# Forward pass of a two-block hybrid-mixer transformer

A Trainium2 kernel in Tile, and a series of changes to it. Each change is traced through the code, then its result is given.

The residual stream stays in eight SBUF tiles `self.x`, with features on partitions and 512 tokens along the free dimension. `wload` fetches each matmul weight by DMA and splits it into a high and a low part, and `mm3` forms each product with such a weight by three matmuls accumulated in PSUM, whose eight banks are shared by the tags `mm` (3), `S` (2), `T` (2) and `o` (1). A sink then moves each finished group's PSUM tile out on the vector or scalar engine. Norms are generators queued in `self.pend`: `start` issues the squares, `tick` issues a further step between matmul groups, and `flush` finishes what is still pending before its result is needed. Dependences between tile accesses set the semaphores, and each tile waits for a slot of its tag.

## The inputs

The reference program's inputs, by name, type and shape:

~~~text
x: float32 [1, 512, 1024]
p: float32 [2, 1, 512, 256]
positions: int32 [1, 512]
in_norm_g: float32 [2, 1024]
w_in: float32 [2, 1024, 2824]
b_in: float32 [2, 2824]
mlstm_f_bias: float32 [2, 4]
mlstm_conv_w: float32 [2, 4, 512]
mlstm_conv_b: float32 [2, 512]
mlstm_norm_g: float32 [2, 256]
hgrn_lb_logits: float32 [2, 256]
hgrn_norm_g: float32 [2, 256]
swa_q_norm_g: float32 [2, 64]
swa_k_norm_g: float32 [2, 64]
swa_sinks: float32 [2, 8]
w_out: float32 [2, 1024, 1024]
mlp_norm_g: float32 [2, 1024]
w_up: float32 [2, 1024, 4096]
w_down: float32 [2, 4096, 1024]
ple_norm_g: float32 [2, 1024]
w_ple_gate: float32 [2, 1024, 1024]
w_ple_proj: float32 [2, 256, 1024]
ple_post_norm_g: float32 [2, 1024]
c_2: float32 [1, 1024]
w_mod_2: float32 [2, 1024, 6144]
b_mod_2: float32 [2, 6144]
g_attn_2: float32 [2, 1024]
w_in_2: float32 [2, 1024, 3078]
diff_lambda_2: float32 [2, 4, 32]
subln_g_2: float32 [2, 64]
forget_bias_2: float32 [2, 6]
w_out_2: float32 [2, 1024, 1024]
g_mlp_2: float32 [2, 1024]
w_up_2: float32 [2, 1024, 5632]
conv_w_2: float32 [2, 3, 2816]
conv_b_2: float32 [2, 2816]
w_down_2: float32 [2, 2816, 1024]
g_final_2: float32 [1024]
~~~

## The kernel

This version passes the check below. Parts that the changes do not touch are left out, as marked.

~~~python
import math
from contextlib import ExitStack, contextmanager
import numpy as np
import concourse.bass as bass
import concourse.tile as tile
from concourse import mybir
F32 = mybir.dt.float32
F32R = mybir.dt.float32r
BF16 = mybir.dt.bfloat16
I32 = mybir.dt.int32
AF = mybir.ActivationFunctionType
ALU = mybir.AluOpType
AX = mybir.AxisListType
PSUM = bass.MemoryType.PSUM
DRAM = bass.MemoryType.DRAM
P = 128
S = 512
NT = S // P
D = 1024
NF = D // P
DEPTH = 2
EPS = 1e-6
SUB_EPS = 1e-5
BIG = -1.0e30
HSLOT = 1056
FULL = (slice(0, S),)
HALVES = (slice(0, S // 2), slice(S // 2, S))
N_TOK1 = (256, 256, 256, 264, 256, 256, 256)
O_SWA, O_MV, O_HI, O_MO, O_HG = 0, 768, 1032, 1288, 1544
NB1 = sum(N_TOK1)
ROW1G = 256 + 256 + 64 + 64 + 8
SWA_ORDER = (0, 4, 1, 5, 2, 6, 3, 7)
# ... lines 33 to 37 left out
def _rows(ap, shape):
    return ap.broadcast_to(shape)
class Builder:
    def __init__(self, ctx, tc, d, out, cfg=None):
        self.tc, self.nc, self.d, self.out = tc, tc.nc, d, out
        self.cfg = cfg or {}
        nc = self.nc
        pool = lambda n, **k: ctx.enter_context(tc.tile_pool(name=n, bufs=1, **k))
        self.cp, self.gp, self.wp, self.sp = pool("cp"), pool("gp"), pool("wp"), pool("sp")
        self.pp, self.dp = pool("pp", space=PSUM), pool("dp", space=DRAM)
        cp = self.cp
        self.sets = ("A", "B")
        self.nmm, self.banks = 0, ("mm",)
        self.pend, self.pause = [], self.cfg.get("pause", (9000, 15000))
        self.x = []
        for i in range(NF):
            t = cp.tile([P, S], F32, name=f"x{i}")
            nc.sync.dma_start(t, d["xT"][:, i * S:(i + 1) * S])
            self.x.append(t)
        self.ident = cp.tile([P, P], F32, name="ident")
        nc.gpsimd.dma_start(self.ident, d["c_ident"])
        self.ones = cp.tile([P, P], F32, name="ones")
        nc.vector.memset(self.ones, 1.0)
        self.R1 = cp.tile([P, S], F32, name="R1")
        self.rt1 = cp.tile([P, NT], F32, name="rt1")
        self.mod = [cp.tile([P, 48], F32, name=f"mod{l}") for l in range(DEPTH)]
        self.v1 = [self.load_vec(cp, "vec1", l, [P, 32], f"vec1_{l}", eng=nc.scalar) for l in range(DEPTH)]
    def pool(self, name):
        return self.tc.tile_pool(name=name, bufs=1, reuse_waits="tile")
    def slot(self, which, dt=F32):
        return self.gp.tile([P, S], dt, name="slot" + which, tag=which, bufs=16)
    @contextmanager
    def wide(self):
        self.banks = ("mm", "S", "T")
        yield
        self.banks = ("mm",)
    def mm(self):
        self.nmm += 1
        return self.ps(self.banks[self.nmm % len(self.banks)])
    def tmp(self):
        return self.sp.tile([P, S], F32, name="tmp", tag="tmp", bufs=4)
    def ps(self, tag, shape=(P, S), name=None):
        bufs = {'mm': 3, 'S': 2, 'T': 2, 'o': 1}[tag]
        return self.pp.tile(list(shape), F32, name=name or "ps_" + tag, tag="ps_" + tag, bufs=bufs)
    def rsqrt(self, pool, out, src, scale, eps, n, name, part=P):
        nc = self.nc
        v = pool.tile([P, n], F32, name=name + "_v", tag="rs_v%d" % n, bufs=2)[:part]
        t = pool.tile([P, n], F32, name=name + "_t", tag="rs_t%d" % n, bufs=2)[:part]
        nc.vector.tensor_scalar(v, src, scale, eps, ALU.mult, ALU.add)
        oi = out.bitcast(I32)
        nc.vector.tensor_scalar(oi, v.bitcast(I32), 1, None, ALU.arith_shift_right)
        nc.vector.tensor_scalar(oi, oi, -1, 0x5F3759DF, ALU.mult, ALU.add)
        for _ in range(3):
            nc.vector.tensor_tensor(t, out, out, ALU.mult)
            nc.vector.scalar_tensor_tensor(t, t, -0.5, v, ALU.mult, ALU.mult)
            nc.vector.scalar_tensor_tensor(out, t, 1.5, out, ALU.add, ALU.mult)
    def split(self, hi, lo, src, eng=None):
        nc = self.nc
        nc.scalar.copy(hi, src)
        nc.vector.tensor_tensor(lo, src, hi.bitcast(F32), ALU.subtract)
    def wload(self, name, idx, n, pool=None, parts=2):
        nc, wp = self.nc, self.wp
        hs, step = [], n // parts
        if pool is not None:
            mt = [self.mtile(pool) for _ in range(-(-n // S))]
        with self.tc.high_priority():
            for j in range(parts):
                raw = wp.tile([P, HSLOT], F32, name="wr", tag="wr", bufs=3)[:, :step]
                nc.sync.dma_start(raw, self.d[name][idx][:, j * step:(j + 1) * step])
                if pool is None:
                    hi = wp.tile([P, HSLOT], F32R, name="wh", tag="wh", bufs=4)[:, :step]
                    lo = wp.tile([P, HSLOT], F32R, name="wl", tag="wl", bufs=4)[:, :step]
                    self.split(hi, lo, raw)
                    hs.append((hi, lo))
                    continue
                o = j * step
                while o < (j + 1) * step:
                    c = min(S - o % S, (j + 1) * step - o)
                    u = slice(o % S, o % S + c)
                    self.split(*(t[:, u] for t in mt[o // S]), raw[:, o - j * step:o - j * step + c])
                    o += c
        if pool is None:
            return lambda o, c: tuple(t[:, o % step:o % step + c] for t in hs[o // step])
        return lambda o, c: tuple(t[:, o % S:o % S + c] for t in mt[o // S])
    def mtile(self, pool):
        return (pool.tile([P, S], F32R, name="m_h", tag="m_h", bufs=self.nm),
                pool.tile([P, S], F32R, name="m_l", tag="m_l", bufs=self.nm))
    def mm3(self, out, prs):
        nc = self.nc
        n = len(prs)
        for i, (ah, al, bh, bl) in enumerate(prs):
            nc.tensor.matmul(out, ah, bh, start=i == 0, stop=False)
            nc.tensor.matmul(out, ah, bl, start=False, stop=False)
            nc.tensor.matmul(out, al, bh, start=False, stop=i == n - 1)
    def feat_group(self, w, kt, ng, act, sink, m0=0, parts=FULL):
        for sl in parts:
            for m in range(ng):
                pt = self.mm()[:, :sl.stop - sl.start]
                self.mm3(pt, [w((m * kt + k) * P, P) + (act[k][0][:, sl], act[k][1][:, sl]) for k in range(kt)])
                self.tick(3 * kt * (sl.stop - sl.start))
                sink(m0 + m, pt, sl)
    def tok_group(self, w, kt, c, act, sink, ts=range(NT)):
        for t in ts:
            pt = self.mm()[:, :c]
            tt = slice(t * P, t * P + P)
            self.mm3(pt, [(act[k][0][:, tt], act[k][1][:, tt]) + w(k * c, c) for k in range(kt)])
            self.tick(3 * kt * c)
            sink(t, pt)
    def start(self, steps):
        self.flush(1)
        next(steps)
        self.pend.append([steps, 0.0, self.pause[0]])
    def tick(self, work):
        if self.pend:
            self.pend[0][1] += work
            if self.pend[0][1] >= self.pend[0][2]:
                self.step()
    def step(self):
        self.pend[0][1:] = 0.0, self.pause[1]
        try:
            next(self.pend[0][0])
        except StopIteration:
            self.pend.pop(0)
    def flush(self, left=0):
        while len(self.pend) > left:
            self.step()
    def norm_stats(self, xs, sl, R, rt):
        nc = self.nc
        half = lambda tag, bufs: self.sp.tile([P, S // 2], F32, name=tag, tag=tag, bufs=bufs)
        acc = half("n_acc", 2)
        ts = range(sl.start // P, sl.stop // P)
        for i, x in enumerate(xs):
            if i == 0:
                nc.scalar.activation(acc, x[:, sl], AF.Square)
                continue
            sq = self.tmp()[:, 0:S // 2]
            nc.scalar.activation(sq, x[:, sl], AF.Square)
            nc.vector.tensor_tensor(acc, sq, acc, ALU.add)
        yield
        pt = self.ps("mm")
        for u in range(2):
            nc.tensor.matmul(pt[:, u:u + 1], acc[:, u * P:u * P + P], self.ones[:, 0:1], start=True, stop=True)
        rv, gp = rt[:, ts[0]:ts[-1] + 1], nc.gpsimd
        v, y = [self.sp.tile([P, 2], F32, name=n, tag=n, bufs=2) for n in ("n_v", "n_y")]
        nc.vector.tensor_scalar(v, pt[:, 0:2], 1.0 / D, EPS, ALU.mult, ALU.add)
        ri = rv.bitcast(I32)
        nc.vector.tensor_scalar(ri, v.bitcast(I32), 1, None, ALU.arith_shift_right)
        nc.vector.tensor_scalar(ri, ri, -1, 0x5F3759DF, ALU.mult, ALU.add)
        for _ in range(3):
            gp.tensor_tensor(y, rv, rv, ALU.mult)
            gp.tensor_tensor(y, y, v, ALU.mult)
            gp.tensor_scalar(y, y, -0.5, 1.5, ALU.mult, ALU.add)
            gp.tensor_tensor(rv, y, rv, ALU.mult)
        dg = half("n_dg", 1)
        for u, t in enumerate(ts):
            nc.scalar.activation(dg[:, u * P:u * P + P], self.ident, AF.Copy, scale=rt[:, t:t + 1])
        yield
        pr = self.ps("mm")
        nc.tensor.matmul(pr[:, 0:S // 2], self.ones, dg, start=True, stop=True)
        nc.scalar.copy(R[:, sl], pr[:, 0:S // 2])
    def load_vec(self, pool, name, idx, shape, tag, bufs=1, dt=F32, bc=None, eng=None):
        t = pool.tile(shape, dt, name=tag, tag=tag, bufs=bufs)
        src = self.d[name] if idx is None else self.d[name][idx]
        if bc:
            src = src.partition_broadcast(bc)
        (eng or self.nc.gpsimd).dma_start(t, src)
        return t
    def hsplit(self, act, g, sl):
        nc = self.nc
        for i in range(NF):
            h, l = act[i][0][:, sl], act[i][1][:, sl]
            nc.scalar.activation(h, self.x[i][:, sl], AF.Copy, scale=g[:, i:i + 1])
            nc.vector.scalar_tensor_tensor(l, self.x[i][:, sl], g[:, i:i + 1], h.bitcast(F32), ALU.mult, ALU.subtract)
    def pairs(self, sets):
        return [(self.slot(w, F32R), self.slot(w, F32R)) for w in sets]
    def pre_scaled(self, g, sets, R, rt):
        st = {}
        def half(sl):
            if not st:
                st["act"] = self.pairs(sets)
            self.hsplit(st["act"], g, sl)
            yield from self.norm_stats(self.x, sl, R, rt)
        half.st = st
        return half
    def pre_normed(self, g, shift, sets):
        st, nc = {}, self.nc
        def half(sl):
            if not st:
                st["act"] = self.pairs(sets)
            yield from self.norm_stats(self.x, sl, self.R1, self.rt1)
            for i in range(NF):
                h, l = st["act"][i][0][:, sl], st["act"][i][1][:, sl]
                t = self.tmp()[:, sl]
                nc.vector.scalar_tensor_tensor(t, self.x[i][:, sl], g[:, i:i + 1], self.R1[:, sl], ALU.mult, ALU.mult)
                nc.scalar.activation(h, t, AF.Identity, bias=shift[:, i:i + 1])
                nc.vector.scalar_tensor_tensor(l, t, shift[:, i:i + 1], h.bitcast(F32), ALU.add, ALU.subtract)
        half.st = st
        return half
    def block1_consts(self, pool):
        nc, d = self.nc, self.d
        self.c_swam = self.load_vec(pool, "c_swam", None, [P, 256], "c_swam")
        self.c_lvl = self.load_vec(pool, "c_lvl", None, [P, 7 * 64], "c_lvl", dt=I32)
    def rope1(self, pool):
        nc = self.nc
        pos = pool.tile([P, NT], I32, name="pos")
        nc.gpsimd.dma_start(pos, self.d["posT"])
        inv = pool.tile([P, 8], F32, name="inv")
        nc.gpsimd.dma_start(inv, self.d["c_inv"].partition_broadcast(P))
        pf = pool.tile([P, NT], F32, name="pf")
        nc.vector.tensor_copy(pf, pos)
        ang = pool.tile([P, NT, 8], F32, name="ang")
# ... lines 249 to 251 left out
        k = pool.tile([P, NT * 8], F32, name="rk")
        r = pool.tile([P, NT * 8], F32, name="rr")
# ... lines 254 to 265 left out
        rc = pool.tile([P, NT * 8], F32, name="rc")
        gt = pool.tile([P, NT * 8], F32, name="rg")
# ... lines 268 to 272 left out
        self.cc = pool.tile([P, NT, 16], F32, name="cc")
        self.ss = pool.tile([P, NT, 16], F32, name="ss")
# ... lines 275 to 280 left out
    def pre_in1(self, l):
        X, _ = self.sets if l == 0 else self.sets[::-1]
        return self.pre_scaled(self.v1[l][:, 0:8], (X,) * NF, self.R1, self.rt1)
    def block1_layer(self, l, nxt):
# ... lines 285 to 290 left out
        _, Y = self.sets
# ... lines 292 to 299 left out
    def mixers1(self, l, mp, act, nxt):
        nc = self.nc
        X, Y = self.sets
# ... lines 303 to 306 left out
        def bias(off, n):
            t = mp.tile([P, 264], F32, name="brow", tag="brow", bufs=2)[:, :n]
            nc.gpsimd.dma_start(t, self.d["row1"][l, off:off + n].partition_broadcast(P))
            return t
        def tok_sink(off, n, dst):
            b = bias(off, n)
            return lambda t, pt: nc.vector.scalar_tensor_tensor(dst(t), pt, rt[:, t:t + 1], b, ALU.mult, ALU.add)
        yf = {}
        def feat_sink(base):
            def sink(m, pt, sl):
                j = base + m
                if j < 4:
                    t = self.slot(Y)
                    y = t
                else:
                    t = mp.tile([P, S + 4], F32, name=f"yf{j}")
                    y = t[:, 4:S + 4]
                nc.vector.tensor_tensor(y, pt, R, ALU.mult)
                nc.scalar.activation(y, y, AF.Identity, bias=fv[:, j:j + 1])
                yf[j] = t
            return sink
        def feat(g):
            self.feat_group(self.wload("w_f1", l * 4 + g, 8 * 256), 8, 2, act, feat_sink(2 * g))
        ysw = [mp.tile([P, 768], F32, name=f"ysw{t}") for t in range(NT)]
        snk = [tok_sink(g * 256, 256, lambda t, g=g: ysw[t][:, g * 256:g * 256 + 256]) for g in range(2)]
        ws = [self.wload("w_t1", l * 3 + g, 8 * 256) for g in range(2)]
        for left, ts in ((1, (0, 1)), (0, (2, 3))):
            for g in range(2):
                def sink(t, pt):
                    self.flush(left)
                    snk[g](t, pt)
                self.tok_group(ws[g], 8, 256, act, sink, ts)
        self.tok_group(self.wload("w_t1", l * 3 + 2, 8 * 256), 8, 256, act,
                       tok_sink(512, 256, lambda t: ysw[t][:, 512:768]))
        if l == 0:
            self.rope1(self.c1)
        with self.pool(f"sw{l}") as sp:
            self.swa(l, mp, sp, ysw, row)
        feat(0)
        feat(1)
        yhi = [mp.tile([P, 256], F32, name=f"yhi{t}") for t in range(NT)]
# ... lines 348 to 351 left out
        gm = [mp.tile([P, 256], F32, name=f"gm{t}") for t in range(NT)]
        gg = [mp.tile([P, 256], F32, name=f"gg{t}") for t in range(NT)]
        yv = [mp.tile([P, 4, 66], F32, name=f"yv{t}") for t in range(NT)]
        yg = [mp.tile([P, 8], F32, name=f"yg{t}") for t in range(NT)]
        w = self.wload("w_mv1", l, 8 * 264)
        bmv = bias(O_MV, 264)
        def mv_sink(t, pt):
            h3 = lambda ap: ap.rearrange("p (h e) -> p h e", e=64)
            nc.vector.scalar_tensor_tensor(yv[t][:, :, 0:64], h3(pt[:, 0:256]), rt[:, t:t + 1], h3(bmv[:, 0:256]),
                                           ALU.mult, ALU.add)
            nc.gpsimd.memset(yv[t][:, :, 64:66], 1.0)
            nc.vector.scalar_tensor_tensor(yg[t], pt[:, 256:264], rt[:, t:t + 1], bmv[:, 256:264], ALU.mult, ALU.add)
# ... lines 364 to 379 left out
            def gate_sink(t, pt, b=b, dst=dst, silu=silu):
                z = dst[t]
                nc.vector.scalar_tensor_tensor(z, pt, rt[:, t:t + 1], b, ALU.mult, ALU.add)
                th = self.tmp()[:, 0:256]
                nc.scalar.activation(th, z, AF.Tanh, scale=0.5)
                if silu:
                    nc.vector.scalar_tensor_tensor(th, th, 1.0, z, ALU.add, ALU.mult)
                    nc.vector.tensor_tensor(z, th, gh[:, 256:512], ALU.mult)
                else:
                    nc.vector.scalar_tensor_tensor(z, th, 1.0, gh[:, 0:256], ALU.add, ALU.mult)
# ... lines 390 to 407 left out
    def to_feat(self, which, src, tag="T"):
        nc = self.nc
        pt = self.ps(tag)
        for t in range(NT):
            nc.tensor.transpose(pt[:, t * P:t * P + P], src[t], self.ident)
        h, lo = self.slot(which, F32R), self.slot(which, F32R)
        self.split(h, lo, pt)
        return h, lo
    def swa(self, l, mp, sp, ysw, row):
# ... lines 417 to 419 left out
        gqk = sp.tile([P, 64], F32, name="gqk")
        nc.vector.tensor_tensor(gqk, gq, gk, ALU.mult)
        nc.vector.tensor_copy(gqk[:, 0:16], gk[:, 0:16])
        ssq = sp.tile([P, NT * 10], F32, name="sw_ssq")
# ... lines 424 to 429 left out
        rr = sp.tile([P, NT * 10], F32, name="sw_r")
        self.rsqrt(sp, rr, ssq, 1.0 / 64, EPS, NT * 10, "sw")
        rq8 = sp.tile([P, NT * 10], F32, name="sw_r8")
        nc.vector.tensor_scalar(rq8, rr, 0.125, None, ALU.mult)
        for t in range(NT):
# ... lines 435 to 441 left out
            a = sp.tile([P, 10, 16], F32, name="sw_a", tag="sw_a", bufs=2)
            b = sp.tile([P, 10, 16], F32, name="sw_b", tag="sw_b", bufs=2)
# ... lines 444 to 456 left out
        for t in range(NT):
# ... lines 458 to 461 left out
            mx = sp.tile([P, 8], F32, name="sw_mx", tag="sw_mx", bufs=2)
            es = sp.tile([P, 8], F32, name="sw_es", tag="sw_es", bufs=2)
            den = sp.tile([P, 8], F32, name="sw_den", tag="sw_den", bufs=2)
            r8 = rq8[:, t * 10:t * 10 + 8]
            po = self.ps("o")
            for j in range(8):
# ... lines 468 to 470 left out
                s = sp.tile([P, 256], F32, name="sw_s", tag="sw_s", bufs=4)[:, :w]
# ... lines 472 to 480 left out
                if j % 2 == 1:
                    pT = sp.tile([P, S], F32, name="sw_pT", tag="sw_pT", bufs=2)
# ... lines 483 to 495 left out
    def hgrn(self, l, mp, yf, yhi):
        nc = self.nc
        X, Y = self.sets
        sp = mp
        if l > 0:
            lg = self.load_vec(sp, "lb1", None, [P, 4], "lb1")
            lt = sp.tile([P, 16], F32, name="lb_t")
# ... lines 503 to 516 left out
        one = sp.tile([P, 1], F32, name="hg_one")
        nc.vector.memset(one, 1.0)
        q_, k_, G_, qG, kt_, eE = [], [], [], [], [], []
        for i in range(2):
# ... lines 521 to 525 left out
            G = self.slot(Y)
# ... lines 527 to 544 left out
            ee = sp.tile([P, NT], F32, name=f"hg_ee{i}")
# ... lines 546 to 557 left out
            kt = sp.tile([P, 3 * P], F32, name=f"hg_kt{i}")
            nc.scalar.copy(kt, pt[:, 0:3 * P])
            q_.append(q); k_.append(k); G_.append(G); qG.append(qg); kt_.append(kt); eE.append(ee)
        st = [[None] + [sp.tile([P, P], F32, name=f"hg_st{i}{c}") for c in range(3)] for i in range(2)]
# ... lines 562 to 575 left out
        A = [self.slot(Y) for h in range(4)]
# ... lines 577 to 648 left out
        ssq = sp.tile([P, 16], F32, name="hg_ssq")
# ... lines 650 to 653 left out
        r = sp.tile([P, 16], F32, name="hg_r")
        self.rsqrt(sp, r, ssq, 1.0 / 64, EPS, 16, "hg")
        self.hgo = oS, r
    def hgrn_out(self, gg):
        oS, r = self.hgo
        for t in range(NT):
            for h in range(4):
                g, o = gg[t][:, h * 64:h * 64 + 64], (t % 2) * 256 + h * 64
                self.nc.vector.scalar_tensor_tensor(g, oS[t // 2][:, o:o + 64], r[:, t * 4 + h:t * 4 + h + 1], g,
                                                    ALU.mult, ALU.mult)
    def mlstm(self, l, mp, sp, yf, yv, yg, fv, fb):
        nc = self.nc
        X, Y = self.sets
# ... lines 667 to 671 left out
        one = sp.tile([4, 1], F32, name="ml_one")
        nc.vector.memset(one, 1.0)
        f, e = [sp.tile([P, S], F32, name="ml_W", tag="ml_W", bufs=2)[0:4, :] for _ in range(2)]
        a, M = [sp.tile([P, S], F32, name=n, tag=n, bufs=1)[0:4, :] for n in ("ml_P0", "ml_Md")]
# ... lines 676 to 687 left out
        md = self.dp.tile([1, 4 * S], F32, name=f"ml_md{l}")
# ... lines 689 to 694 left out
        ac = sp.tile([P, 32], F32, name="ml_ac")
        nc.vector.tensor_copy(ac, pc[:, 0:32])
        guard = sp.tile([P, 16], F32, name="ml_gd")
        nc.scalar.activation(guard, ac[:, 16:32], AF.Exp)
        cw, cb = fv[:, 8:24], fv[:, 24:28]
        cw2 = sp.tile([P, 16], F32, name="ml_cw")
        cb2 = sp.tile([P, 4], F32, name="ml_cb")
# ... lines 702 to 706 left out
        for i in (0, 2, 1, 3):
            y = yf[4 + i]
            nc.vector.memset(y[:, 0:4], 0.0)
            z = sp.tile([P, S], F32, name="ml_W", tag="ml_W", bufs=2)
# ... lines 711 to 714 left out
            th = sp.tile([P, S], F32, name="ml_W", tag="ml_W", bufs=2)
# ... lines 716 to 720 left out
        nS = sp.tile([P, NT, 4, 66], F32, name="ml_nS")
        self.mlo = nS, guard
        yield
        for h in range(4):
# ... lines 725 to 729 left out
            Md = sp.tile([P, NT, P], F32, name="ml_Md", tag="ml_Md", bufs=1)
            nc.gpsimd.affine_select(Md, Mb.rearrange("p (c t) -> p c t", t=P), [[0, NT], [1, P]], ALU.is_ge, 1.0e30,
                                    base=0, channel_multiplier=-1)
            for j in range(NT):
# ... lines 734 to 737 left out
                W = sp.tile([P, S], F32, name="ml_W", tag="ml_W", bufs=2)[:, :w]
# ... lines 739 to 742 left out
                Pj = sp.tile([P, w], F32, name=f"ml_P{j}", tag=f"ml_P{j}", bufs=1)
# ... lines 744 to 752 left out
    def mlstm_out(self, mp, sp, gm):
# ... lines 754 to 756 left out
        r = sp.tile([P, 16], F32, name="ml_r")
# ... lines 758 to 760 left out
        ssq = sp.tile([P, 16], F32, name="ml_ssq")
# ... lines 762 to 767 left out
        rs = sp.tile([P, 16], F32, name="ml_rs")
# ... lines 769 to 775 left out
    def mlp1(self, l, fp, act, nxt):
        nc, d = self.nc, self.d
        X, Y = self.sets
        vec = self.v1[l]
        self.nm = 8
        acts = {}
        def up(c):
            out = []
            def sink(m, pt, sl):
                r = self.tmp()
                nc.scalar.activation(r, pt, AF.Relu)
                nc.vector.tensor_tensor(r, r, r, ALU.mult)
                h, lo = self.mtile(fp)
                self.split(h, lo, r)
                out.append((h, lo))
            for g in range(2):
                self.feat_group(self.wload("w_up1", l * 16 + c * 2 + g, 8 * 256), 8, 2, act, sink)
            acts[c] = out
        self.silu_c(fp)
        yt = lambda: fp.tile([P, S], F32, name="yacc", tag="yacc", bufs=NF)
        yacc = [yt() for m in range(NF)]
        R2 = self.R1
        R = fp.tile([P, S], F32, name="g_R")
        rt = fp.tile([P, NT], F32, name="g_rt")
        pre = self.pre_scaled(vec[:, 16:24], (X,) * NF, R, rt)
        def down(c):
            def sink(m, pt, sl):
                if c == 0:
                    nc.scalar.copy(yacc[m], pt)
                else:
                    nc.vector.tensor_tensor(yacc[m][:, sl], yacc[m][:, sl], pt, ALU.add)
                if c == 7:
                    nc.vector.tensor_tensor(yacc[m][:, sl], yacc[m][:, sl], R2[:, sl], ALU.mult)
                    nc.vector.tensor_tensor(self.x[m][:, sl], self.x[m][:, sl], yacc[m][:, sl], ALU.add)
            ws = [self.wload("w_dn1", l * 16 + c * 2 + g, 4 * 512) for g in range(2)]
            for sl in HALVES if c == 7 else FULL:
                for g in range(2):
                    self.feat_group(ws[g], 4, 4, acts[c], sink, 4 * g, (sl,))
                if c == 7:
                    self.start(pre(sl))
        up(0)
        self.flush()
        nc.scalar.activation(R2, R2, AF.Square)
        for c in range(1, 8):
            up(c)
# ... lines 821 to 823 left out
        for k in range(2):
            raw = self.tmp()
            nc.gpsimd.dma_start(raw, d["pT"][l][:, k * S:k * S + S])
            h, lo = self.mtile(fp)
            self.split(h, lo, raw)
            pe.append((h, lo))
        self.mod_part(l, fp, 42, 48)
        self.mod_done(l, fp)
        down(7)
        act, ee = pre.st["act"], yacc
        Re = R2
        gh = vec[:, 24:32]
        nc.vector.tensor_scalar(gh, gh, 0.5, None, ALU.mult)
        def enorm(sl):
            yield from self.norm_stats(ee, sl, Re, rt)
            for m in range(NF):
                nc.vector.scalar_tensor_tensor(ee[m][:, sl], ee[m][:, sl], gh[:, m:m + 1], Re[:, sl], ALU.mult, ALU.mult)
        def gsink(m, pt, sl):
            z = self.tmp()[:, sl]
            nc.vector.tensor_tensor(z, pt, R[:, sl], ALU.mult)
            nc.scalar.activation(z, z, AF.Tanh, scale=0.5)
            nc.vector.scalar_tensor_tensor(ee[m][:, sl], z, 1.0, ee[m][:, sl], ALU.add, ALU.mult)
            nc.vector.tensor_tensor(self.x[m][:, sl], self.x[m][:, sl], ee[m][:, sl], ALU.add)
        w = self.wload("w_pp1", l, 2 * 1024)
        for sl in HALVES:
            self.feat_group(w, 2, 8, pe, lambda m, pt, sl: nc.scalar.copy(ee[m][:, sl], pt), 0, (sl,))
            self.start(enorm(sl))
        ws = [self.wload("w_pg1", l * 4 + g, 8 * 256, fp if g >= 2 else None) for g in range(4)]
        self.flush(1)
        for sl in HALVES:
            for g in range(4):
                if g == 1:
                    self.flush(0 if sl.start else 1)
                self.feat_group(ws[g], 8, 2, act, gsink, 2 * g, (sl,))
                if g == 3 and not sl.start:
                    self.flush()
            if nxt:
                self.start(nxt(sl))
    def mod_done(self, l, pool):
        nc, mod = self.nc, self.mod[l]
        vec = self.load_vec(pool, "vec2", l, [P, 64], "vec2")
        nc.vector.tensor_tensor(mod, mod, vec[:, 16:64], ALU.add)
        nc.vector.scalar_tensor_tensor(mod[:, 8:16], mod[:, 8:16], 1.0, vec[:, 0:8], ALU.add, ALU.mult)
        nc.vector.scalar_tensor_tensor(mod[:, 32:40], mod[:, 32:40], 1.0, vec[:, 8:16], ALU.add, ALU.mult)
        nc.vector.tensor_scalar(mod[:, 40:48], mod[:, 40:48], 0.5, None, ALU.mult)
    def silu_c(self, pool):
        nc = self.nc
        self.sc = self.load_vec(pool, "c_row", None, [P, D], "sc", bc=P)
        th = pool.tile([P, D], F32, name="sc_th", tag="wm", bufs=2)
        nc.scalar.activation(th, self.sc, AF.Tanh, scale=0.5)
        nc.vector.scalar_tensor_tensor(self.sc, th, 1.0, self.sc, ALU.add, ALU.mult)
        nc.vector.tensor_scalar(self.sc, self.sc, 0.5, None, ALU.mult)
    def mod_part(self, l, pool, j0, j1):
        nc = self.nc
        for j in range(j0, j1):
            w = pool.tile([P, D], F32, name="wm", tag="wm", bufs=2)
            nc.sync.dma_start(w, self.d["w_mod"][l][:, j * D:j * D + D])
            nc.vector.tensor_tensor_reduce(w, w, self.sc, 1.0, 0.0, ALU.mult, ALU.add, accum_out=self.mod[l][:, j:j + 1])
    def block2_consts(self, pool):
        nc = self.nc
        lv = lambda n, w: self.load_vec(pool, n, None, [P, w], n)
        self.c_caus = lv("c_caus", S)
        self.c_dil = lv("c_dil", S)
        self.ra = lv("c_ropea", NT * 64)
        self.rb = lv("c_ropeb", NT * 128)
        self.identb = pool.tile([P, P], BF16, name="identb")
        nc.scalar.copy(self.identb, self.ident)
        self.trib = pool.tile([P, P], BF16, name="trib")
        nc.scalar.copy(self.trib, self.c_caus[:, 3 * P:])
    def pre_in2(self, l):
        return self.pre_normed(self.mod[l][:, 8:16], self.mod[l][:, 0:8], ("A",) * NF)
    def block2_layer(self, l, pre, nxt):
        mid = self.pre_normed(self.mod[l][:, 32:40], self.mod[l][:, 24:32], ("A",) * 6 + ("B",) * 2)
        with self.pool(f"b2m{l}") as mp:
            self.mixers2(l, mp, pre.st["act"], mid)
        if self.cfg.get("stop") == ("mix2", l):
            return
        with self.pool(f"b2f{l}") as fp, self.wide():
            self.mlp2(l, fp, mid.st["act"], nxt)
    def rope_group(self, mp, pt, t, tab, half, nh):
        nc = self.nc
        w = nh * 2 * half
        a = mp.tile([P, 256], F32, name="rp_a", tag="rp_a", bufs=6)[:, :w]
        b = mp.tile([P, 256], F32, name="rp_b", tag="rp_b", bufs=2)[:, :w]
# ... lines 908 to 915 left out
        return a
    def rope_proj(self, mp, w, act, tab, half, dst):
        nc = self.nc
        a = {}
        def sink(t, pt):
            a[t] = self.rope_group(mp, pt, t, tab, half, 128 // half)
        self.tok_group(w, 8, 256, act, sink)
        for f in range(2):
            tp = self.ps("mm")
            for t in range(NT):
                nc.tensor.transpose(tp[:, t * P:t * P + P], a[t][:, f * P:f * P + P], self.ident)
            nc.scalar.copy(dst[f], tp)
    def softmax_block(self, mp, q, k, t, in1, scale, tri=False, row=None):
# ... lines 929 to 935 left out
        s = mp.tile([P, S], F32, name="at_s", tag="at_s", bufs=5)[:, :w]
        st = mp.tile([P, 2], F32, name="at_st", tag="at_st", bufs=8)
# ... lines 938 to 941 left out
    def pv(self, mp, s, t, po, v):
        nc = self.nc
        w = (t + 1) * P
        tp = self.ps("T")
        for c in range(t + 1):
            nc.tensor.transpose(tp[:, c * P:c * P + P], s[:, c * P:c * P + P], self.ident)
        pT = mp.tile([P, S], F32, name="at_pT", tag="at_pT", bufs=3)[:, :w]
        nc.scalar.copy(pT, tp[:, :w])
        for c in range(t + 1):
            nc.tensor.matmul(po, pT[:, c * P:c * P + P], v(c), start=c == 0, stop=c == t)
    def mixers2(self, l, mp, act, nxt):
        nc = self.nc
        X, Y = "A", "B"
# ... lines 955 to 958 left out
        qk = [self.slot(Y) for m in range(6)]
        ws = [self.wload("w_c2", l * 3 + g, 8 * 256) for g in range(2)]
        qk_sink = lambda m, pt, sl: nc.scalar.copy(qk[m][:, sl], pt)
        for left, sl in zip((1, 0), HALVES):
            self.flush(left)
            for g in range(2):
                self.feat_group(ws[g], 8, 2, act, qk_sink, 2 * g, (sl,))
        self.feat_group(self.wload("w_c2", l * 3 + 2, 8 * 256), 8, 2, act, qk_sink, 4)
        yc = [mp.tile([P, 390], F32, name=f"yc{t}") for t in range(NT)]
        w = self.wload("w_cv2", l, 8 * 390, parts=4)
        self.tok_group(w, 8, 390, act, lambda t, pt: nc.scalar.copy(yc[t], pt))
        pf = self.ps("o")
        for t in range(NT):
            nc.tensor.transpose(pf[0:6, t * P:t * P + P], yc[t][:, 384:390], self.ident)
        f = mp.tile([6, S], F32, name="fg_f")
        e = mp.tile([6, S], F32, name="fg_e")
        one = mp.tile([6, 1], F32, name="fg_one")
# ... lines 976 to 983 left out
        fd = self.dp.tile([1, 6 * S], F32, name=f"fg_d{l}")
        nc.gpsimd.dma_start(fd.rearrange("o (h s) -> (o h) s", h=6), f)
        for t in reversed(range(NT)):
            po = self.ps("o")
            den = mp.tile([P, 6], F32, name="at_den", tag="at_den", bufs=2)
            for h in range(6):
                fbt = mp.tile([P, S], F32, name="fg_b", tag="fg_b", bufs=3)
# ... lines 991 to 994 left out
                nc.vector.reciprocal(den[:, h:h + 1], dn)
                self.pv(mp, s, t, po[:, h * 64:h * 64 + 64], lambda c: yc[c][:, h * 64:h * 64 + 64])
            nc.vector.tensor_tensor(yc[t][:, 0:384].rearrange("p (h e) -> p h e", e=64),
                                    po[:, 0:384].rearrange("p (h e) -> p h e", e=64),
                                    den.unsqueeze(2).broadcast_to([P, 6, 64]), ALU.mult)
        qkb = [self.slot(Y) for m in range(6)]
        for g in range(3):
            w = self.wload("w_b2", l * 3 + g, 8 * 256)
            self.rope_proj(mp, w, act, self.rb, 32, qkb[2 * g:2 * g + 2])
        yb = [mp.tile([P, 384], F32, name=f"yb{t}") for t in range(NT)]
        w = self.wload("w_bv2", l, 8 * 384, parts=4)
        self.tok_group(w, 8, 384, act, lambda t, pt: nc.scalar.copy(yb[t], pt))
        for t in reversed(range(NT)):
            po = self.ps("o")
            den = mp.tile([P, 6], F32, name="at_den", tag="at_den", bufs=2)
            for h in range(6):
# ... lines 1011 to 1013 left out
                nc.vector.reciprocal(den[:, h:h + 1], dn)
                self.pv(mp, s, t, po[:, h * 64:h * 64 + 64], lambda c: yb[c][:, h * 64:h * 64 + 64])
            nc.vector.tensor_tensor(yb[t].rearrange("p (h e) -> p h e", e=64),
                                    po[:, 0:384].rearrange("p (h e) -> p h e", e=64),
# ... lines 1018 to 1022 left out
        ya = [mp.tile([P, 256], F32, name=f"ya{t}") for t in range(NT)]
# ... lines 1024 to 1027 left out
        lam = mp.tile([P, 4], F32, name="lam")
        junk = mp.tile([P, 32], F32, name="lam_j")
# ... lines 1030 to 1036 left out
        def attend(t):
            po = self.ps("o")
            den = mp.tile([P, 4], F32, name="df_den", tag="df_den", bufs=2)
            for h in range(4):
# ... lines 1041 to 1046 left out
                c = mp.tile([P, 1], F32, name="df_c", tag="df_c", bufs=4)
# ... lines 1048 to 1057 left out
            ssq = mp.tile([P, 4], F32, name="df_ssq", tag="df_ssq", bufs=2)
            nc.vector.tensor_reduce(ssq, sq, AX.X, ALU.add)
            r = mp.tile([P, 4], F32, name="df_r", tag="df_r", bufs=2)
# ... lines 1061 to 1065 left out
        wo = None
        def sink(m, pt, sl):
            nc.vector.scalar_tensor_tensor(self.x[m][:, sl], pt, mod[:, 16 + m:17 + m], self.x[m][:, sl],
                                           ALU.mult, ALU.add)
        for sl in HALVES:
# ... lines 1071 to 1078 left out
            for i in range(2):
                pt = self.ps("T")[:, 0:S // 2]
                for u, t in enumerate(ts):
                    nc.tensor.transpose(pt[:, u * P:u * P + P], yo[t][:, i * P:i * P + P], self.ident)
                self.split(aa[i][0][:, sl], aa[i][1][:, sl], pt)
            self.feat_group(wo, 2, 8, aa, sink, 0, (sl,))
            self.start(nxt(sl))
    def mlp2(self, l, fp, act, nxt):
        nc = self.nc
        mod = self.mod[l]
        self.nm = 12
        cv = self.load_vec(fp, "conv2", l, [P, 4 * NF2], "conv2")
        acts = {}
        offs = np.cumsum((0,) + CH2)
        chunk = [c for c in range(len(CH2)) for _ in range(CH2[c])]
        def up1(j, w, parts):
            cw = cv[:, 4 * j:4 * j + 4]
            gp = fp.tile([P, S + 2], F32, name="c_g", tag="c_g", bufs=2)
            z = self.tmp()
            h, lo = self.mtile(fp)
            nc.gpsimd.memset(gp[:, 0:2], 0.0)
            def sink(m, pt, sl):
                a, b = sl.start, sl.stop
                zz = z[:, sl]
                if m == 0:
                    nc.scalar.copy(gp[:, a + 2:b + 2], pt)
                    nc.vector.tensor_scalar(zz, gp[:, a:b], cw[:, 0:1], cw[:, 3:4], ALU.mult, ALU.add)
                    nc.vector.scalar_tensor_tensor(zz, gp[:, a + 1:b + 1], cw[:, 1:2], zz, ALU.mult, ALU.add)
                    nc.vector.scalar_tensor_tensor(zz, gp[:, a + 2:b + 2], cw[:, 2:3], zz, ALU.mult, ALU.add)
                    th = self.tmp()[:, sl]
                    nc.scalar.activation(th, zz, AF.Tanh, scale=0.5)
                    nc.vector.scalar_tensor_tensor(zz, th, 1.0, zz, ALU.add, ALU.mult)
                else:
                    nc.vector.tensor_tensor(zz, zz, pt, ALU.mult)
                    self.split(h[:, sl], lo[:, sl], zz)
# ... lines 1114 to 1116 left out
        def up(c):
            js = range(offs[c], offs[c + 1])
            if c == 0:
                two = [up1(j, self.wload("w_up2", l * NF2 + j, 8 * 256), HALVES) for j in js[:2]]
                for left, sl in zip((1, 0), HALVES):
                    self.flush(left)
                    for u in two:
                        next(u)()
                for u in two:
                    next(u, None)
                js = js[2:]
            for j in js:
                for u in up1(j, self.wload("w_up2", l * NF2 + j, 8 * 256), FULL):
                    u()
        def down(c):
            def sink(m, pt, sl):
                nc.vector.scalar_tensor_tensor(self.x[m][:, sl], pt, mod[:, 40 + m:41 + m], self.x[m][:, sl],
                                               ALU.mult, ALU.add)
            kt = CH2[c]
            ld = lambda g: self.wload(f"w_dn2_{kt}", l * CH2.count(kt) * 4 + (c % 2) * 4 + g, kt * 256,
                                      fp if c == 3 and g >= 2 else None)
            if c < 3:
                for g in range(4):
                    self.feat_group(ld(g), kt, 2, acts[c], sink, 2 * g)
                return
            ws = [ld(g) for g in range(4)]
            for sl in HALVES:
                for g in range(4):
                    self.feat_group(ws[g], kt, 2, acts[c], sink, 2 * g, (sl,))
                if nxt:
                    self.start(nxt(sl))
        up(0)
        for c in range(1, 4):
            up(c)
            down(c - 1)
        down(3)
    def final(self):
        nc = self.nc
        g = self.load_vec(self.cp, "gfin", None, [P, 8], "gfin")
        def half(sl):
            R = self.R1
            yield from self.norm_stats(self.x, sl, R, self.rt1)
            for i in range(NF):
                o = self.tmp()[:, sl]
                nc.vector.scalar_tensor_tensor(o, self.x[i][:, sl], g[:, i:i + 1], R[:, sl], ALU.mult, ALU.mult)
                nc.sync.dma_start(self.out[:, i * S + sl.start:i * S + sl.stop], o)
        return half
    def dump(self):
        for i in range(NF):
            self.nc.sync.dma_start(self.out[:, i * S:(i + 1) * S], self.x[i])
def build(tc, d, out, cfg=None):
    with ExitStack() as ctx:
        b = Builder(ctx, tc, d, out, cfg)
        cfg = cfg or {}
# ... lines 1171 to 1192 left out
def _grp(w, widths, kind):
    K, N = w.shape
    out, o = [], 0
    for c in widths:
        g = w[:, o:o + c].reshape(K // P, P, c).transpose(1, 0, 2)
        if kind == "f":
            g = g.reshape(P, K // P, c // P, P).transpose(0, 2, 1, 3)
        out.append(g.reshape(P, -1))
        o += c
    assert o == N
    return out
def _feat(v):
    return v.reshape(-1, P).T
def pack(inp):
# ... lines 1207 to 1245 left out
    f["fbias1"] = a["mlstm_f_bias"][:, :, None]
    f["lb1"] = np.concatenate([_feat(a["hgrn_lb_logits"][l]) for l in range(DEPTH)], 1)
    f["c_row"] = a["c_2"][0]
    f["w_mod"] = a["w_mod_2"].transpose(0, 2, 1).reshape(DEPTH, 48, P, D).transpose(0, 2, 1, 3).reshape(DEPTH, P, -1)
    f["vec2"] = np.stack([np.concatenate([_feat(a["g_attn_2"][l]), _feat(a["g_mlp_2"][l]), _feat(a["b_mod_2"][l])], 1)
                          for l in range(DEPTH)])
    off = np.cumsum([0, 256, 256, 256, 384, 384, 384, 384, 384, 384, 6])
    qa, ka, va, qb, kb, vb, qc, kc, vc, fz = [np.arange(off[i], off[i + 1]) for i in range(10)]
    cat = lambda *u: np.concatenate(u)
    n2 = {n: [] for n in ("w_c2", "w_cv2", "w_b2", "w_bv2", "w_a2", "w_av2", "w_oa2", "w_ob2", "w_up2", "w_dn2_6",
                          "w_dn2_5", "row2", "conv2")}
    for l in range(DEPTH):
        w = a["w_in_2"][l]
        n2["w_c2"] += _grp(w[:, cat(qc, kc)], (256,) * 3, "f")
        n2["w_cv2"] += _grp(w[:, cat(vc, fz)], (390,), "t")
        n2["w_b2"] += _grp(w[:, cat(qb, kb)], (256,) * 3, "t")
        n2["w_bv2"] += _grp(w[:, vb], (384,), "t")
        n2["w_a2"] += _grp(w[:, cat(qa, ka)], (256,) * 2, "t")
        n2["w_av2"] += _grp(w[:, va], (256,), "t")
        wo = a["w_out_2"][l]
        n2["w_oa2"] += _grp(np.concatenate([wo[640:1024], wo[256:640]]), (256,) * 4, "f")
        n2["w_ob2"] += _grp(wo[0:256], (1024,), "f")
        ug = a["w_up_2"][l].reshape(D, 2, NF2, P)[:, ::-1].transpose(0, 2, 1, 3).reshape(D, -1)
        n2["w_up2"] += _grp(ug, (256,) * NF2, "f")
        o = 0
        for kc_ in CH2:
# ... lines 1272 to 1304 left out
def kernel(**inputs):
    import concourse.bacc as bacc
    from concourse.bass_utils import run_bass_kernel_spmd
    arrays = pack(inputs)
    nc = bacc.Bacc("TRN2", target_bir_lowering=False, num_devices=1)
    d = {k: nc.dram_tensor(k, v.shape, mybir.dt.from_np(v.dtype), kind="ExternalInput").ap() for k, v in arrays.items()}
    out = nc.dram_tensor("outT", (P, NF * S), F32, kind="ExternalOutput").ap()
    with tile.TileContext(nc, schedule_with_timeline_sim=True) as tc:
        build(tc, d, out)
    r = run_bass_kernel_spmd(nc, [arrays], core_ids=[0])
    o = r.results[0]["outT"].reshape(P, NF, S).transpose(2, 1, 0).reshape(1, S, D)
    return np.ascontiguousarray(o)
~~~

## The check

Each version is built for the chip and then run in the instruction-level simulator with its race detector on. The run must end, and the outputs must be finite and agree with the reference within bounds. A version can fail by a data race (a PSUM bank conflict among them), a semaphore race, a deadlock, NaN or inf, wrong values, a read of memory that it has not written, or a refusal by the build. The simulator fills memory that was never written with NaN and refuses most reads of bytes that still belong to an earlier tile. Tile gives a tile its slot at its first write; tiles of one tag take their slots in the order in which the code first writes them, while other ready work may be reordered; a deadlock over slots is found when the kernel is built.

## Change 1, to the kernel above

~~~diff
--- before.py
+++ after.py
@@ -47,7 +47,7 @@
         self.pp, self.dp = pool("pp", space=PSUM), pool("dp", space=DRAM)
         cp = self.cp
         self.sets = ("A", "B")
-        self.nmm, self.banks = 0, ("mm",)
+        self.nmm, self.banks, self.late = 0, ("mm",), None
         self.pend, self.pause = [], self.cfg.get("pause", (9000, 15000))
         self.x = []
         for i in range(NF):
@@ -68,9 +68,9 @@
         return self.gp.tile([P, S], dt, name="slot" + which, tag=which, bufs=16)
     @contextmanager
     def wide(self):
-        self.banks = ("mm", "S", "T")
+        old, self.banks = self.banks, ("mm", "S", "T")
         yield
-        self.banks = ("mm",)
+        self.banks = old
     def mm(self):
         self.nmm += 1
         return self.ps(self.banks[self.nmm % len(self.banks)])
@@ -135,14 +135,28 @@
                 pt = self.mm()[:, :sl.stop - sl.start]
                 self.mm3(pt, [w((m * kt + k) * P, P) + (act[k][0][:, sl], act[k][1][:, sl]) for k in range(kt)])
                 self.tick(3 * kt * (sl.stop - sl.start))
-                sink(m0 + m, pt, sl)
+                self.emit(sink, m0 + m, pt, sl)
     def tok_group(self, w, kt, c, act, sink, ts=range(NT)):
         for t in ts:
             pt = self.mm()[:, :c]
             tt = slice(t * P, t * P + P)
             self.mm3(pt, [(act[k][0][:, tt], act[k][1][:, tt]) + w(k * c, c) for k in range(kt)])
             self.tick(3 * kt * c)
-            sink(t, pt)
+            self.emit(sink, t, pt)
+    @contextmanager
+    def held(self, left):
+        self.late = []
+        with self.wide():
+            yield
+        self.flush(left)
+        late, self.late = self.late, None
+        for sink, args in late:
+            sink(*args)
+    def emit(self, sink, *args):
+        if self.late is None:
+            sink(*args)
+        else:
+            self.late.append((sink, args))
     def start(self, steps):
         self.flush(1)
         next(steps)
@@ -331,11 +345,9 @@
         snk = [tok_sink(g * 256, 256, lambda t, g=g: ysw[t][:, g * 256:g * 256 + 256]) for g in range(2)]
         ws = [self.wload("w_t1", l * 3 + g, 8 * 256) for g in range(2)]
         for left, ts in ((1, (0, 1)), (0, (2, 3))):
-            for g in range(2):
-                def sink(t, pt):
-                    self.flush(left)
-                    snk[g](t, pt)
-                self.tok_group(ws[g], 8, 256, act, sink, ts)
+            with self.held(left):
+                for g in range(2):
+                    self.tok_group(ws[g], 8, 256, act, snk[g], ts)
         self.tok_group(self.wload("w_t1", l * 3 + 2, 8 * 256), 8, 256, act,
                        tok_sink(512, 256, lambda t: ysw[t][:, 512:768]))
         if l == 0:
@@ -785,6 +797,8 @@
                 r = self.tmp()
                 nc.scalar.activation(r, pt, AF.Relu)
                 nc.vector.tensor_tensor(r, r, r, ALU.mult)
+                if c == 7:
+                    nc.vector.tensor_tensor(r, r, R2, ALU.mult)
                 h, lo = self.mtile(fp)
                 self.split(h, lo, r)
                 out.append((h, lo))
@@ -800,13 +814,16 @@
         pre = self.pre_scaled(vec[:, 16:24], (X,) * NF, R, rt)
         def down(c):
             def sink(m, pt, sl):
+                if c == 7:
+                    nc.vector.tensor_tensor(self.x[m][:, sl], self.x[m][:, sl], pt, ALU.add)
+                    return
                 if c == 0:
                     nc.scalar.copy(yacc[m], pt)
                 else:
-                    nc.vector.tensor_tensor(yacc[m][:, sl], yacc[m][:, sl], pt, ALU.add)
-                if c == 7:
-                    nc.vector.tensor_tensor(yacc[m][:, sl], yacc[m][:, sl], R2[:, sl], ALU.mult)
-                    nc.vector.tensor_tensor(self.x[m][:, sl], self.x[m][:, sl], yacc[m][:, sl], ALU.add)
+                    nc.vector.tensor_tensor(yacc[m], yacc[m], pt, ALU.add)
+                if c == 6:
+                    nc.vector.tensor_tensor(yacc[m], yacc[m], R2, ALU.mult)
+                    nc.vector.tensor_tensor(self.x[m], self.x[m], yacc[m], ALU.add)
             ws = [self.wload("w_dn1", l * 16 + c * 2 + g, 4 * 512) for g in range(2)]
             for sl in HALVES if c == 7 else FULL:
                 for g in range(2):
@@ -849,15 +866,15 @@
             self.feat_group(w, 2, 8, pe, lambda m, pt, sl: nc.scalar.copy(ee[m][:, sl], pt), 0, (sl,))
             self.start(enorm(sl))
         ws = [self.wload("w_pg1", l * 4 + g, 8 * 256, fp if g >= 2 else None) for g in range(4)]
-        self.flush(1)
         for sl in HALVES:
-            for g in range(4):
-                if g == 1:
-                    self.flush(0 if sl.start else 1)
+            if not sl.start:
+                with self.held(1):
+                    for g in range(2):
+                        self.feat_group(ws[g], 8, 2, act, gsink, 2 * g, (sl,))
+            for g in range(0 if sl.start else 2, 4):
                 self.feat_group(ws[g], 8, 2, act, gsink, 2 * g, (sl,))
-                if g == 3 and not sl.start:
-                    self.flush()
             if nxt:
+                self.flush()
                 self.start(nxt(sl))
     def mod_done(self, l, pool):
         nc, mod = self.nc, self.mod[l]
@@ -1086,7 +1103,7 @@
     def mlp2(self, l, fp, act, nxt):
         nc = self.nc
         mod = self.mod[l]
-        self.nm = 12
+        self.nm, self.fo = 12, fp
         cv = self.load_vec(fp, "conv2", l, [P, 4 * NF2], "conv2")
         acts = {}
         offs = np.cumsum((0,) + CH2)
@@ -1150,6 +1167,8 @@
             up(c)
             down(c - 1)
         down(3)
+        if l == DEPTH - 1:
+            self.flush()
     def final(self):
         nc = self.nc
         g = self.load_vec(self.cp, "gfin", None, [P, 8], "gfin")
@@ -1157,7 +1176,7 @@
             R = self.R1
             yield from self.norm_stats(self.x, sl, R, self.rt1)
             for i in range(NF):
-                o = self.tmp()[:, sl]
+                o = self.fo.tile([P, S // 2], F32, name="fo", tag="fo", bufs=4)
                 nc.vector.scalar_tensor_tensor(o, self.x[i][:, sl], g[:, i:i + 1], R[:, sl], ALU.mult, ALU.mult)
                 nc.sync.dma_start(self.out[:, i * S + sl.start:i * S + sl.stop], o)
         return half
~~~

The change defers the sinks of some matmul groups until pending norm steps are flushed, applies `R2` to chunk 7 in `up` and to the other chunks at `c == 6`, and writes final outputs through `fo` tiles. Two things are to be checked: whether groups kept unread in `held` leave `norm_stats` the PSUM slots it needs, and whether every chunk reaches `self.x` scaled by `R2` exactly once.

`held` sets `self.banks` to `("mm", "S", "T")`, and each `held` block covers four tiles: two groups times two token tiles in `mixers1`, two groups times two `m` in `mlp1`. Four consecutive values of `self.nmm` modulo three give one tag two tiles and the other tags one each. Tags `S` and `T` have 2 slots and `mm` has 3, so at least one `mm` slot stays out of the held set. A step of `norm_stats` takes at most one `mm` tile, `pt` or `pr`, and issues its reader in that same step, so this slot serves all steps in turn before `held` calls the late sinks.

`R2` holds one factor per token column, so scaling may stand before or after the matmul over features. For chunk 7, `up` multiplies `r` before `self.split`, and the `c == 7` branch of `down` adds `pt` and returns. Chunks 0 to 6 gather in `yacc`, which the `c == 6` branch multiplies once and adds to `self.x`. `enorm` overwrites `R2` only after `down(7)`. Each of the eight chunks is scaled once. The `self.flush()` at the end of the last `mlp2` issues any pending step of `final` while `fp`, which owns the `fo` tiles, is still open.

Verdict: it passes the check.

Result: the version passed the check.

## Change 2, to the kernel above

~~~diff
--- before.py
+++ after.py
@@ -48,7 +48,7 @@
         cp = self.cp
         self.sets = ("A", "B")
         self.nmm, self.banks = 0, ("mm",)
-        self.pend, self.pause = [], self.cfg.get("pause", (9000, 15000))
+        self.pend, self.pause = [], self.cfg.get("pause", 6000)
         self.x = []
         for i in range(NF):
             t = cp.tile([P, S], F32, name=f"x{i}")
@@ -95,13 +95,13 @@
         nc = self.nc
         nc.scalar.copy(hi, src)
         nc.vector.tensor_tensor(lo, src, hi.bitcast(F32), ALU.subtract)
-    def wload(self, name, idx, n, pool=None, parts=2):
+    def wload(self, name, idx, n, pool=None):
         nc, wp = self.nc, self.wp
-        hs, step = [], n // parts
+        hs, step = [], n // 2
         if pool is not None:
             mt = [self.mtile(pool) for _ in range(-(-n // S))]
         with self.tc.high_priority():
-            for j in range(parts):
+            for j in range(2):
                 raw = wp.tile([P, HSLOT], F32, name="wr", tag="wr", bufs=3)[:, :step]
                 nc.sync.dma_start(raw, self.d[name][idx][:, j * step:(j + 1) * step])
                 if pool is None:
@@ -146,14 +146,14 @@
     def start(self, steps):
         self.flush(1)
         next(steps)
-        self.pend.append([steps, 0.0, self.pause[0]])
+        self.pend.append([steps, 0.0])
     def tick(self, work):
         if self.pend:
             self.pend[0][1] += work
-            if self.pend[0][1] >= self.pend[0][2]:
+            if self.pend[0][1] >= self.pause:
                 self.step()
     def step(self):
-        self.pend[0][1:] = 0.0, self.pause[1]
+        self.pend[0][1] = 0.0
         try:
             next(self.pend[0][0])
         except StopIteration:
@@ -177,20 +177,11 @@
         pt = self.ps("mm")
         for u in range(2):
             nc.tensor.matmul(pt[:, u:u + 1], acc[:, u * P:u * P + P], self.ones[:, 0:1], start=True, stop=True)
-        rv, gp = rt[:, ts[0]:ts[-1] + 1], nc.gpsimd
-        v, y = [self.sp.tile([P, 2], F32, name=n, tag=n, bufs=2) for n in ("n_v", "n_y")]
-        nc.vector.tensor_scalar(v, pt[:, 0:2], 1.0 / D, EPS, ALU.mult, ALU.add)
-        ri = rv.bitcast(I32)
-        nc.vector.tensor_scalar(ri, v.bitcast(I32), 1, None, ALU.arith_shift_right)
-        nc.vector.tensor_scalar(ri, ri, -1, 0x5F3759DF, ALU.mult, ALU.add)
-        for _ in range(3):
-            gp.tensor_tensor(y, rv, rv, ALU.mult)
-            gp.tensor_tensor(y, y, v, ALU.mult)
-            gp.tensor_scalar(y, y, -0.5, 1.5, ALU.mult, ALU.add)
-            gp.tensor_tensor(rv, y, rv, ALU.mult)
+        rv = rt[:, ts[0]:ts[-1] + 1]
+        self.rsqrt(self.sp, rv, pt[:, 0:2], 1.0 / D, EPS, 2, "n")
         dg = half("n_dg", 1)
         for u, t in enumerate(ts):
-            nc.scalar.activation(dg[:, u * P:u * P + P], self.ident, AF.Copy, scale=rt[:, t:t + 1])
+            nc.vector.tensor_scalar(dg[:, u * P:u * P + P], self.ident, rt[:, t:t + 1], None, ALU.mult)
         yield
         pr = self.ps("mm")
         nc.tensor.matmul(pr[:, 0:S // 2], self.ones, dg, start=True, stop=True)
@@ -965,8 +956,9 @@
                 self.feat_group(ws[g], 8, 2, act, qk_sink, 2 * g, (sl,))
         self.feat_group(self.wload("w_c2", l * 3 + 2, 8 * 256), 8, 2, act, qk_sink, 4)
         yc = [mp.tile([P, 390], F32, name=f"yc{t}") for t in range(NT)]
-        w = self.wload("w_cv2", l, 8 * 390, parts=4)
-        self.tok_group(w, 8, 390, act, lambda t, pt: nc.scalar.copy(yc[t], pt))
+        for name, c0, cn in (("w_va2", 0, 196), ("w_vb2", 196, 194)):
+            w = self.wload(name, l, 8 * cn)
+            self.tok_group(w, 8, cn, act, lambda t, pt: nc.scalar.copy(yc[t][:, c0:c0 + cn], pt))
         pf = self.ps("o")
         for t in range(NT):
             nc.tensor.transpose(pf[0:6, t * P:t * P + P], yc[t][:, 384:390], self.ident)
@@ -1002,8 +994,9 @@
             w = self.wload("w_b2", l * 3 + g, 8 * 256)
             self.rope_proj(mp, w, act, self.rb, 32, qkb[2 * g:2 * g + 2])
         yb = [mp.tile([P, 384], F32, name=f"yb{t}") for t in range(NT)]
-        w = self.wload("w_bv2", l, 8 * 384, parts=4)
-        self.tok_group(w, 8, 384, act, lambda t, pt: nc.scalar.copy(yb[t], pt))
+        for g in range(2):
+            w = self.wload("w_bv2", l * 2 + g, 8 * 192)
+            self.tok_group(w, 8, 192, act, lambda t, pt: nc.scalar.copy(yb[t][:, g * 192:g * 192 + 192], pt))
         for t in reversed(range(NT)):
             po = self.ps("o")
             den = mp.tile([P, 6], F32, name="at_den", tag="at_den", bufs=2)
@@ -1252,14 +1245,16 @@
     off = np.cumsum([0, 256, 256, 256, 384, 384, 384, 384, 384, 384, 6])
     qa, ka, va, qb, kb, vb, qc, kc, vc, fz = [np.arange(off[i], off[i + 1]) for i in range(10)]
     cat = lambda *u: np.concatenate(u)
-    n2 = {n: [] for n in ("w_c2", "w_cv2", "w_b2", "w_bv2", "w_a2", "w_av2", "w_oa2", "w_ob2", "w_up2", "w_dn2_6",
+    n2 = {n: [] for n in ("w_c2", "w_va2", "w_vb2", "w_b2", "w_bv2", "w_a2", "w_av2", "w_oa2", "w_ob2", "w_up2", "w_dn2_6",
                           "w_dn2_5", "row2", "conv2")}
     for l in range(DEPTH):
         w = a["w_in_2"][l]
         n2["w_c2"] += _grp(w[:, cat(qc, kc)], (256,) * 3, "f")
-        n2["w_cv2"] += _grp(w[:, cat(vc, fz)], (390,), "t")
+        g = _grp(w[:, cat(vc, fz)], (196, 194), "t")
+        n2["w_va2"].append(g[0])
+        n2["w_vb2"].append(g[1])
         n2["w_b2"] += _grp(w[:, cat(qb, kb)], (256,) * 3, "t")
-        n2["w_bv2"] += _grp(w[:, vb], (384,), "t")
+        n2["w_bv2"] += _grp(w[:, vb], (192,) * 2, "t")
         n2["w_a2"] += _grp(w[:, cat(qa, ka)], (256,) * 2, "t")
         n2["w_av2"] += _grp(w[:, va], (256,), "t")
         wo = a["w_out_2"][l]
~~~

The change uses one pause of 6000, always loads weights in two parts, computes the norm's reciprocal root with `rsqrt` on the vector engine, and splits the `w_cv2` and `w_bv2` projections in two. Two things are to be checked: whether every `w(k * c, c)` slice lies within one loaded part and fills its own columns, and whether earlier norm steps always find a free `ps_mm` slot.

`wload` cuts a weight into parts of `step = n // 2` columns, and its lambda picks part `o // step`. `tok_group` asks for `w(k * c, c)` with eight values of `k` and `n` equal to eight times `c`, so `step` is four times `c`. Slice `k` lies in part `k // 4`, starts at `(k % 4) * c` and ends within the part. The three steps are 784, 776 and 768, below `HSLOT` at 1056. Sinks run inside `tok_group`, while `c0`, `cn` and `g` hold their loop values. They fill columns 0:196 and 196:390 of `yc`, 0:192 and 192:384 of `yb`, and `_grp` cuts at the same widths.

Tag `ps_mm` has 3 slots. `tick` stands between a group's matmuls and its sink, so one group tile is unread there, and the sinks of earlier groups are already issued. A step adds `pt`, read by the first instruction of `rsqrt`, or `pr`, read by the copy into `R`, each within its own step. At most two slots are needed whenever the 6000 is reached, and three exist.

Verdict: it passes the check.

Result: the version passed the check.

## Change 3, to the kernel above

~~~diff
--- before.py
+++ after.py
@@ -177,20 +177,11 @@
         pt = self.ps("mm")
         for u in range(2):
             nc.tensor.matmul(pt[:, u:u + 1], acc[:, u * P:u * P + P], self.ones[:, 0:1], start=True, stop=True)
-        rv, gp = rt[:, ts[0]:ts[-1] + 1], nc.gpsimd
-        v, y = [self.sp.tile([P, 2], F32, name=n, tag=n, bufs=2) for n in ("n_v", "n_y")]
-        nc.vector.tensor_scalar(v, pt[:, 0:2], 1.0 / D, EPS, ALU.mult, ALU.add)
-        ri = rv.bitcast(I32)
-        nc.vector.tensor_scalar(ri, v.bitcast(I32), 1, None, ALU.arith_shift_right)
-        nc.vector.tensor_scalar(ri, ri, -1, 0x5F3759DF, ALU.mult, ALU.add)
-        for _ in range(3):
-            gp.tensor_tensor(y, rv, rv, ALU.mult)
-            gp.tensor_tensor(y, y, v, ALU.mult)
-            gp.tensor_scalar(y, y, -0.5, 1.5, ALU.mult, ALU.add)
-            gp.tensor_tensor(rv, y, rv, ALU.mult)
+        rv = rt[:, ts[0]:ts[-1] + 1]
+        self.rsqrt(self.sp, rv, pt[:, 0:2], 1.0 / D, EPS, 2, "n")
         dg = half("n_dg", 1)
         for u, t in enumerate(ts):
-            nc.scalar.activation(dg[:, u * P:u * P + P], self.ident, AF.Copy, scale=rt[:, t:t + 1])
+            nc.vector.tensor_scalar(dg[:, u * P:u * P + P], self.ident, rt[:, t:t + 1], None, ALU.mult)
         yield
         pr = self.ps("mm")
         nc.tensor.matmul(pr[:, 0:S // 2], self.ones, dg, start=True, stop=True)
~~~

The change replaces the GpSimd Newton steps in `norm_stats` with a call to `rsqrt` on the vector engine and builds `dg` there instead of on the scalar engine. Two things are to be checked: whether `rsqrt` leaves the same reciprocal root in the `rt` slice `rv` when its source is PSUM, and whether the single `n_dg` buffer is free whenever the vector engine writes it.

`pt` is read once in `rsqrt`, by `nc.vector.tensor_scalar(v, src, scale, eps, ALU.mult, ALU.add)`. The Trainium skill's PSUM page lets VectorE take one tensor input from PSUM, and `v`, `t` and `rt` lie in SBUF. The two integer instructions that form the seed are those of the removed lines. Each of three passes squares `out`, multiplies by -0.5 and `v`, adds 1.5 and multiplies by `out`; the removed GpSimd lines compute the same expression. `out` is `rv`, exactly the two columns that the `dg` loop reads, and that tracked dependence makes the reads wait for the last pass.

`dg` is written in the second step of a norm and read by the `pr` matmul in its third. `step` advances only `self.pend[0]`, and `start` runs only the first step of a new norm. A second norm therefore reaches its `dg` after the first has issued its third step and been popped. That matmul needs one `mm` slot, and `tick` or a flushing sink leaves at most one group tile unread out of 3. The single `n_dg` slot is thus always handed on.

Verdict: it passes the check.

Result: the version passed the check.

## Change 4, on top of change 2

~~~diff
--- before.py
+++ after.py
@@ -177,11 +177,20 @@
         pt = self.ps("mm")
         for u in range(2):
             nc.tensor.matmul(pt[:, u:u + 1], acc[:, u * P:u * P + P], self.ones[:, 0:1], start=True, stop=True)
-        rv = rt[:, ts[0]:ts[-1] + 1]
-        self.rsqrt(self.sp, rv, pt[:, 0:2], 1.0 / D, EPS, 2, "n")
+        rv, gp = rt[:, ts[0]:ts[-1] + 1], nc.gpsimd
+        v, y = [self.sp.tile([P, 2], F32, name=n, tag=n, bufs=2) for n in ("n_v", "n_y")]
+        nc.vector.tensor_scalar(v, pt[:, 0:2], 1.0 / D, EPS, ALU.mult, ALU.add)
+        ri = rv.bitcast(I32)
+        nc.vector.tensor_scalar(ri, v.bitcast(I32), 1, None, ALU.arith_shift_right)
+        nc.vector.tensor_scalar(ri, ri, -1, 0x5F3759DF, ALU.mult, ALU.add)
+        for _ in range(3):
+            gp.tensor_tensor(y, rv, rv, ALU.mult)
+            gp.tensor_tensor(y, y, v, ALU.mult)
+            gp.tensor_scalar(y, y, -0.5, 1.5, ALU.mult, ALU.add)
+            gp.tensor_tensor(rv, y, rv, ALU.mult)
         dg = half("n_dg", 1)
         for u, t in enumerate(ts):
-            nc.vector.tensor_scalar(dg[:, u * P:u * P + P], self.ident, rt[:, t:t + 1], None, ALU.mult)
+            nc.scalar.activation(dg[:, u * P:u * P + P], self.ident, AF.Copy, scale=rt[:, t:t + 1])
         yield
         pr = self.ps("mm")
         nc.tensor.matmul(pr[:, 0:S // 2], self.ones, dg, start=True, stop=True)
~~~

The change moves the Newton steps of `norm_stats` from `rsqrt` on the vector engine to GpSimd, using tiles `n_v` and `n_y`, and builds `dg` on the scalar engine. Two things are to be checked: whether every GpSimd operand lies in SBUF and is written before it is read, and whether the `rt` columns hold the finished root when the scalar engine reads them as `scale`.

`v` and `y` come from `self.sp`, which is created without `space=PSUM`, and `rv` is a slice of `rt`, a tile of `cp` or of `fp`. `pt` is read only by `nc.vector.tensor_scalar(v, pt[:, 0:2], 1.0 / D, EPS, ALU.mult, ALU.add)`, so GpSimd, which by the Trainium skill's PSUM page has no path to PSUM, never sees it. The vector engine writes `v` and seeds `rv` through `ri` before the loop, and the first GpSimd line writes all of `y` from `rv`. Every operand spans the same 128 partitions, so each Q7 core reads only partitions that it wrote itself or that a tracked vector write filled.

`ts` names two columns, and `rv` is `rt[:, ts[0]:ts[-1] + 1]`, the same two. Each pass ends with `gp.tensor_tensor(rv, y, rv, ALU.mult)`, which rewrites both. The scalar engine's `scale=rt[:, t:t + 1]` reads those bytes and is issued after the third pass, so the tracked read-after-write dependence makes it wait on that write's semaphore. `dg` then holds the finished root on its diagonal.

Verdict: it passes the check.

Result: the version passed the check.

## Change 5, on top of change 1

~~~diff
--- before.py
+++ after.py
@@ -345,9 +345,11 @@
         snk = [tok_sink(g * 256, 256, lambda t, g=g: ysw[t][:, g * 256:g * 256 + 256]) for g in range(2)]
         ws = [self.wload("w_t1", l * 3 + g, 8 * 256) for g in range(2)]
         for left, ts in ((1, (0, 1)), (0, (2, 3))):
-            with self.held(left):
-                for g in range(2):
-                    self.tok_group(ws[g], 8, 256, act, snk[g], ts)
+            for g in range(2):
+                def sink(t, pt):
+                    self.flush(left)
+                    snk[g](t, pt)
+                self.tok_group(ws[g], 8, 256, act, sink, ts)
         self.tok_group(self.wload("w_t1", l * 3 + 2, 8 * 256), 8, 256, act,
                        tok_sink(512, 256, lambda t: ysw[t][:, 512:768]))
         if l == 0:
@@ -797,8 +799,6 @@
                 r = self.tmp()
                 nc.scalar.activation(r, pt, AF.Relu)
                 nc.vector.tensor_tensor(r, r, r, ALU.mult)
-                if c == 7:
-                    nc.vector.tensor_tensor(r, r, R2, ALU.mult)
                 h, lo = self.mtile(fp)
                 self.split(h, lo, r)
                 out.append((h, lo))
~~~

The change replaces `held` in `mixers1` with a sink that flushes pending norm steps before calling `snk[g]`, and removes the multiplication by `R2` for chunk 7 in `up`. Two things are to be checked: whether each sink runs with its own `g` and `left` after the norm that writes its `rt` columns, and whether chunk 7's contribution is scaled by `R2` before `down` adds it to `self.x`.

With `self.late` at `None`, `emit` calls `sink` at once inside `tok_group`, so `g` and `left` still hold the values of their own loop trip. Before reading `rt`, a sink for tokens 0 and 1 calls `self.flush(1)`, which finishes the first half's norm. For tokens 2 and 3 it calls `self.flush(0)`, which finishes the second. One `mm` tile is unread during these steps and 3 slots exist, so this place holds.

`act` carries unnormalised features, so each chunk's squared ReLU owes the factor `R2`, squared once after `up(0)`. The version it starts from paid it in `up` for `c == 7`, and that line is gone. In `down`, the `c == 7` branch still adds `pt` straight to `self.x` and returns. The only multiplication by the squared `R2` left is in the `c == 6` branch, on `yacc`, which holds chunks 0 to 6.

Chunk 7, one eighth of the hidden features, therefore enters `self.x` without its per-token factor, in both layers. No later line applies that factor, so the output is finite but wrong by far more than rounding.

Verdict: it gives wrong values.

Result: the version gave wrong values.

~~~text
output 0 (1, 512, 1024): relative error 1.299e+00 (under 2e-2 is asked for); farthest at (0, 428, 183): 47.492225646972656 for -38.1682014465332
~~~
